# A change to a kernel

A Trainium2 kernel in Tile. Each change is traced through the code before it is run; then its result is given, and at the end why.

## The inputs

From the reference program:

~~~python
D_MODEL = 2048
BATCH = 1
SEQ = 512
DEPTH = 1
CHUNK = 64
Q_BLOCK = 2 * CHUNK
MIX_WIDTH = D_MODEL
ATTN_WIDTH = MIX_WIDTH // 2
ATTN_HEADS = 8
ATTN_HEAD_DIM = ATTN_WIDTH // ATTN_HEADS
LRU_WIDTH = MIX_WIDTH - ATTN_WIDTH
LRU_BLOCKS = 8
LRU_BLOCK_DIM = LRU_WIDTH // LRU_BLOCKS
CONV_WIDTH = 4
LRU_C = 8.0
OFF_Q = 0
OFF_K = OFF_Q + ATTN_WIDTH
OFF_V = OFF_K + ATTN_WIDTH
OFF_F = OFF_V + ATTN_WIDTH
OFF_LX = OFF_F + ATTN_HEADS
OFF_LY = OFF_LX + LRU_WIDTH
IN_COLS = OFF_LY + LRU_WIDTH
PEER_HEADS = 8
PEER_N_KEYS = 128
PEER_N_EXPERTS = PEER_N_KEYS * PEER_N_KEYS
PEER_QUERY_DIM = 256
PEER_HALF = PEER_QUERY_DIM // 2
PEER_TOPK = 16
PEER_TOKEN_BLOCK = 128
N_ADA = 6
EPS = 1e-6
kernel_name = 'hymba_fox_rglru_peer_adaln'
_drawn_inputs = setup_inputs
def setup_inputs(seed: int = 0) -> dict:
    key = jax.random.key(seed)
    ks = jax.random.split(key, 26)
    f32 = jnp.float32
    L, D = DEPTH, D_MODEL
    def nrm(k, shape, scale):
        return jax.random.normal(k, shape, f32) * scale
    a0 = jax.random.uniform(ks[12], (L, LRU_WIDTH), f32, 0.9, 0.999) ** (1.0 / LRU_C)
    return {
        'x': nrm(ks[0], (BATCH, SEQ, D), 1.0),
        'c': nrm(ks[1], (BATCH, D), 1.0),
        'w_ada': nrm(ks[2], (L, D, N_ADA * D), 0.5 * D ** -0.5),
        'b_ada': nrm(ks[3], (L, N_ADA * D), 0.01),
        'g_mix': 1.0 + nrm(ks[4], (L, D), 0.05),
        'w_in': nrm(ks[5], (L, D, IN_COLS), D ** -0.5),
        'b_f': jax.random.uniform(ks[6], (L, ATTN_HEADS), f32, 1.0, 4.0),
        'conv_w': nrm(ks[7], (L, CONV_WIDTH, LRU_WIDTH), CONV_WIDTH ** -0.5),
        'conv_b': nrm(ks[8], (L, LRU_WIDTH), 0.01),
        'lru_w_a': nrm(ks[9], (L, LRU_BLOCKS, LRU_BLOCK_DIM, LRU_BLOCK_DIM), LRU_BLOCK_DIM ** -0.5),
        'lru_b_a': nrm(ks[10], (L, LRU_WIDTH), 0.01),
        'lru_w_x': nrm(ks[11], (L, LRU_BLOCKS, LRU_BLOCK_DIM, LRU_BLOCK_DIM), LRU_BLOCK_DIM ** -0.5),
        'lru_b_x': nrm(ks[13], (L, LRU_WIDTH), 0.01),
        'lru_lambda': jnp.log(a0) - jnp.log1p(-a0),
        'g_attn_out': 1.0 + nrm(ks[14], (L, ATTN_WIDTH), 0.05),
        'g_lru_out': 1.0 + nrm(ks[15], (L, LRU_WIDTH), 0.05),
        'w_out': nrm(ks[16], (L, MIX_WIDTH, D), MIX_WIDTH ** -0.5),
        'g_ffn': 1.0 + nrm(ks[17], (L, D), 0.05),
        'peer_w_q': nrm(ks[18], (L, D, PEER_HEADS * PEER_QUERY_DIM), D ** -0.5),
        'peer_k1': nrm(ks[19], (L, PEER_HEADS, PEER_N_KEYS, PEER_HALF), PEER_HALF ** -0.5),
        'peer_k2': nrm(ks[20], (L, PEER_HEADS, PEER_N_KEYS, PEER_HALF), PEER_HALF ** -0.5),
        'peer_u': nrm(ks[21], (L, PEER_N_EXPERTS, D), D ** -0.5),
        'peer_v': nrm(ks[22], (L, PEER_N_EXPERTS, D), 1.0),
        'g_final': 1.0 + nrm(ks[23], (D,), 0.05),
    }
def setup_inputs(seed=0):
    import zlib
    import numpy as np
    out = dict(_drawn_inputs(seed))
    spreads = {}
    factors = {'conv_b': 3.893,
     'lru_b_a': 39.652,
     'lru_b_x': 8.0,
     'g_attn_out': 2.847,
     'g_lru_out': 2.672}
    for name, (base, spread) in spreads.items():
        noise = np.random.default_rng([zlib.crc32(name.encode()), seed]).standard_normal(out[name].shape)
        drawn = base * np.exp(spread * noise) if base else spread * noise
        out[name] = __import__('jax').numpy.asarray(drawn.astype(out[name].dtype))
    for name, factor in factors.items():
        out[name] = (out[name] * factor).astype(out[name].dtype)
    return out
~~~

## The kernel

This version passes the check below. Parts that the changes do not touch are left out, as marked.

~~~python
import math
from contextlib import ExitStack
import concourse.bass as bass
import concourse.tile as tile
from concourse import mybir
from concourse._compat import with_exitstack
F32 = mybir.dt.float32
F32R = mybir.dt.float32r
BF = mybir.dt.bfloat16
I32 = mybir.dt.int32
U32 = mybir.dt.uint32
AF = mybir.ActivationFunctionType
OP = mybir.AluOpType
AX = mybir.AxisListType
PSUM = bass.MemoryType.PSUM
DRAM = bass.MemoryType.DRAM
S, D, H = 512, 2048, 8
NT = S // 128
KC = D // 128
EPS = 1e-6
NB = 128
C = 8
# ... lines 23 to 29 stand in the diff
COLS = [("b_ada", 96), ("g_mix", 16), ("g_ffn", 16), ("g_attn_out", 8), ("g_lru_out", 8),
        ("conv_w", 32), ("conv_b", 8), ("lru_b_a", 8), ("lru_b_x", 8), ("lru_lambda", 8)]
COFF = {}
NCOL = 0
for _n, _w in COLS:
    COFF[_n] = NCOL
    NCOL += _w
# ... lines 37 to 44 stand in the diff
    V, A, PE, G = nc.vector, nc.scalar, nc.tensor, nc.gpsimd
    def pool(stack, name, bufs=1, **kw):
        return stack.enter_context(tc.tile_pool(name=name, bufs=bufs, reuse_waits="tile", **kw))
    const = pool(ctx, "const")
    raw = pool(ctx, "raw", 4)
    hl = pool(ctx, "hl", 3)
    dram = ctx.enter_context(tc.tile_pool(name="dram", bufs=1, space=DRAM))
    cols = const.tile([128, NCOL], F32, name="cols")
    nc.scalar.dma_start(cols, a["cols"])
    def col(n, i):
        return cols[:, COFF[n] + i:COFF[n] + i + 1]
    jp = const.tile([128, 128], I32, name="jp")
    G.iota(jp, pattern=[[1, 128]], base=0, channel_multiplier=-1)
    ident = const.tile([128, 128], F32, name="ident")
    V.tensor_scalar(ident, jp, 0.0, None, op0=OP.is_equal)
    identb = const.tile([128, 128], BF, name="identb")
    V.tensor_scalar(identb, jp, 0.0, None, op0=OP.is_equal)
    maskb = const.tile([128, 128], BF, name="maskb")
    V.tensor_scalar(maskb, jp, 0.0, -1e30, op0=OP.is_gt, op1=OP.mult)
    iota = const.tile([128, 128], F32, name="iota")
    G.iota(iota, pattern=[[1, 128]], base=0, channel_multiplier=0, allow_small_or_imprecise_dtypes=True)
    eps = const.tile([128, 1], F32, name="eps")
    V.memset(eps, EPS)
    ones = const.tile([128, 128], F32, name="ones")
    V.memset(ones, 1.0)
    def hilo(hi, lo, src):
        A.copy(hi, src)
        V.tensor_tensor(out=lo, in0=src, in1=hi, op=OP.subtract)
    def stream(src, n=1024):
        r = raw.tile([128, 1024], F32, name="raw")
        nc.sync.dma_start(r[:, :n], src)
        hi = hl.tile([128, 1024], F32R, name="shi")
        lo = hl.tile([128, 1024], F32R, name="slo")
        hilo(hi[:, :n], lo[:, :n], r[:, :n])
        return hi, lo
    def three(ah, al, bh, bl):
        return ((ah, bh), (ah, bl), (al, bh))
    def rstd(pool, ss, n, scale):
        v = pool.tile([128, 16], F32, name="rs", tag="rs", bufs=4)[:, :n]
        A.activation(v, ss, AF.Sqrt, bias=eps, scale=scale)
        V.reciprocal(v, v)
        return v
    mod = const.tile([128, 6, 16], F32, name="mod")
    b_ada = cols[:, COFF["b_ada"]:COFF["b_ada"] + 96].rearrange("p (s k) -> p s k", s=6)
    gsc = {0: const.tile([128, 16], F32, name="gs1"), 3: const.tile([128, 16], F32, name="gs2")}
    acc = const.tile([128, 6, 16, 2], F32, name="acc")
# ... lines 91 to 96 stand in the diff
    def htile():
        return ([hp.tile([128, S], F32R, name="hh", tag=f"hh{k}") for k in range(KC)],
# ... lines 99 to 111 stand in the diff
                                   op0=OP.mult, op1=OP.mult, accum_out=acc[:, s, k, half:half + 1])
        V.scalar_tensor_tensor(out=mod[:, s, k:k + 1], in0=acc[:, s, k, 0:1], scalar=acc[:, s, k, 1:2],
                               in1=b_ada[:, s, k:k + 1], op0=OP.add, op1=OP.add)
        if s in (1, 4):
            g = col("g_mix" if s == 1 else "g_ffn", k)
            V.scalar_tensor_tensor(out=gsc[s - 1][:, k:k + 1], in0=mod[:, s, k:k + 1], scalar=1.0, in1=g,
                                   op0=OP.add, op1=OP.mult)
    late_ada = [(s, k) for s in (2, 4, 3, 5) for k in range(16)]
    def some_ada(n):
# ... lines 121 to 130 stand in the diff
    nc.scalar.dma_start(wfr, a["w_f"])
# ... lines 132 to 140 stand in the diff
            xt = pro.tile([128, D], F32, name="xt", bufs=2)
            for half in range(2):
                nc.scalar.dma_start(xt[:, half * 1024:half * 1024 + 1024], a["x"][ts, half * 1024:half * 1024 + 1024])
            junk = pro.tile([128, D], BF, name="junk")
            ss = pro.tile([128, 1], F32, name="ss", bufs=4)
            A.activation(junk, xt, AF.Square, accum_out=ss)
# ... lines 147 to 158 stand in the diff
            ada(1, k)
            ada(0, k)
            A.activation(xT[:, k], xT[:, k], AF.Identity, bias=mod[:, 0, k:k + 1], scale=gsc[0][:, k:k + 1])
            A.copy(hh[k], xT[:, k])
            V.tensor_tensor(out=hlo[k], in0=xT[:, k], in1=hh[k], op=OP.subtract)
            wh, wl = stream(a["w_pro"][k], PRO * 128)
            for i, (l, r) in enumerate(three(wfh, wfl, hh[k], hlo[k])):
                PE.matmul(pf[:8], l[:, k * 8:k * 8 + 8], r, start=(k == 0 and i == 0), stop=(k == KC - 1 and i == 2))
            for j in range(PRO):
# ... lines 168 to 176 stand in the diff
    def whilo(src):
        hi, lo = wt(F32R), wt(F32R)
        hilo(hi, lo, src)
        return hi, lo
    def log1p_exp(y, p, n):
        mx = wt()[:p, :n]
        V.tensor_scalar(mx, y, 0.0, None, op0=OP.max)
        e = wt()[:p, :n]
        V.scalar_tensor_tensor(out=e, in0=mx, scalar=-2.0, in1=y, op0=OP.mult, op1=OP.add)
        A.activation(e, e, AF.Exp)
        d = wt()[:p, :n]
        V.tensor_scalar(d, e, 2.0, None, op0=OP.add)
        V.reciprocal(d, d)
        V.tensor_tensor(out=e, in0=e, in1=d, op=OP.mult)
        V.tensor_tensor(out=d, in0=e, in1=e, op=OP.mult)
        q = wt()[:p, :n]
        V.tensor_scalar(q, d, 1.0 / 15, None, op0=OP.mult)
        for k in (13, 11, 9, 7, 5, 3):
            V.scalar_tensor_tensor(out=q, in0=q, scalar=1.0 / k, in1=d, op0=OP.add, op1=OP.mult)
# ... lines 196 to 203 stand in the diff
            early[j] = wt()
# ... lines 205 to 221 stand in the diff
    lp = mc.tile([128, 2, 8], F32, name="lp")
# ... lines 223 to 229 stand in the diff
            for k8 in range(8):
                k = half * 8 + k8
                for i, (l, r) in enumerate(three(wh, wl, hh[k], hlo[k])):
                    PE.matmul(p, l[:, k8 * 128:k8 * 128 + 128], r, start=(k == 0 and i == 0),
                              stop=(k == KC - 1 and i == 2))
        return p
    scale = 128 ** -0.5
    sq = {}
    def square_sum(g, t):
        s = wt()
        A.activation(s, t, AF.Square)
        if g in sq:
            V.tensor_tensor(out=sq[g], in0=sq[g], in1=s, op=OP.add)
        else:
            sq[g] = mc.tile([128, 512], F32, name=f"sq{g}")
            V.tensor_copy(sq[g], s)
    mg = {}
    def head_kq(h):
        if 3 * h < PRO:
            return early[3 * h], early[3 * h + 1]
        k = whilo(proj(3 * h))
        some_ada(1)
        q = whilo(proj(3 * h + 1))
        some_ada(1)
        return k, q
    def head_v(h):
        if 3 * h < PRO:
            return early[3 * h + 2]
        vT = wt()
# ... lines 259 to 261 left out
    def softmax(h, kq):
        (kh, kl), (qh, ql) = kq
        P = []
# ... lines 265 to 268 left out
        for i in (3, 2, 1, 0):
            L = (i + 1) * 128
            sl = slice(i * 128, L)
# ... lines 272 to 278 left out
            st = wk.tile([128, 4], F32, name="st", tag="st", bufs=8)
# ... lines 280 to 287 left out
    def attend(h, P, vT):
# ... lines 289 to 291 left out
        vh, vl = whilo(p)
        po = bank()
        pieces = []
        for grp in ((0,), (1, 3), (2,)):
# ... lines 296 to 298 left out
            for k in grp:
                for i in range(k, NT):
                    PE.transpose(pt[:, off + (i - k) * 128:off + (i - k) * 128 + 128],
                                 P[i][:, k * 128:k * 128 + 128], ident)
                here.append((k, off))
                off += (NT - k) * 128
            ph, pl = wt(F32R), wt(F32R)
            hilo(ph[:, :off], pl[:, :off], pt[:, :off])
            pieces += [(k, o, ph, pl) for k, o in here]
        for m, (k, o, ph, pl) in enumerate(pieces):
            c0 = k * 128
            for n, (l, r) in enumerate(three(vh, vl, ph, pl)):
                PE.matmul(po[:, c0:], l[:, c0:c0 + 128], r[:, o:o + S - c0], start=(m == 0 and n == 0),
                          stop=(m == NT - 1 and n == 2))
        mg[h] = mp.tile([128, S], F32, name="mg", tag="m")
        A.copy(mg[h], po)
        square_sum(0, mg[h])
    prev = None
    for h in range(H):
        kq = head_kq(h)
        if prev is not None:
            attend(*prev)
        P = softmax(h, kq)
        prev = (h, P, head_v(h))
    def lru_a(b):
        gr = wk.tile([128, 256], F32, name="gr", tag="gr", bufs=1)
# ... lines 325 to 331 stand in the diff
        for j in (2, 1, 0):
            s = 3 - j
            V.scalar_tensor_tensor(out=xc[:, s:], in0=lx[:, :S - s], scalar=cw[j], in1=xc[:, s:],
                                   op0=OP.mult, op1=OP.add)
        some_ada(1)
        return xc, whilo(xc), gw
    def lru_gate(b, xc, xhl, gw):
        gp = []
        for g in range(2):
            p = bank()
            for n, (l, r) in enumerate(three(gw[:, g * 128:g * 128 + 128], gw[:, 256 + g * 128:384 + g * 128], *xhl)):
                PE.matmul(p, l, r, start=(n == 0), stop=(n == 2))
            gp.append(p)
        r_, i_ = wt(), wt()
        A.activation(r_, gp[0], AF.Sigmoid, bias=col("lru_b_a", b))
        A.activation(i_, gp[1], AF.Sigmoid, bias=col("lru_b_x", b))
        V.tensor_tensor(out=i_, in0=i_, in1=xc, op=OP.mult)
        th = wt()
        A.activation(th, r_, AF.Tanh, scale=lp[:, 0, b:b + 1])
        A.activation(r_, r_, AF.Exp, scale=lp[:, 1, b:b + 1])
        a2 = wt()
        A.activation(a2, r_, AF.Square)
        V.scalar_tensor_tensor(out=th, in0=a2, scalar=1.0, in1=th, op0=OP.add, op1=OP.mult)
        A.activation(th, th, AF.Sqrt)
        V.tensor_tensor(out=th, in0=th, in1=i_, op=OP.mult)
        hs = wt()
        V.tensor_tensor_scan(hs, r_, th, 0.0, op0=OP.mult, op1=OP.add)
        return hs
    def lru_out(b, hs, ly):
        ge = wt()
        A.activation(ge, ly, AF.Gelu_apprx_tanh)
# ... lines 363 to 390 stand in the diff
            for k in range(4):
                PE.transpose(p[:, k * 128:k * 128 + 128],
                             mod[:, s, q * 4 + k:q * 4 + k + 1].to_broadcast([128, 128]), ident)
            A.copy(tiles[q], p)
        return tiles
    some_ada(max(0, len(late_ada) - 16))
    ga1 = row_bcast([wt() for _ in range(4)], 2, bank)
# ... lines 398 to 404 stand in the diff
                k = k2 * 2 + j
                sl = slice(j * 512, j * 512 + 512)
                for t in range(NT):
                    ts = slice(t * 128, t * 128 + 128)
                    for i, (l, r) in enumerate(((mh[k], wh), (mh[k], wl), (ml[k], wh))):
                        PE.matmul(po[t], l[:, ts], r[:, sl], start=(k == 0 and i == 0), stop=(k == KC - 1 and i == 2))
            if q < 3:
                some_ada(1)
        for t in range(NT):
            xr = wt()
            nc.sync.dma_start(xr, a["x"][t * 128:t * 128 + 128, q * 512:q * 512 + 512])
            m = mp.tile([128, 512], F32, name="x1", tag="m")
            x1[t, q] = m
            V.tensor_tensor(out=m, in0=po[t], in1=ga1[q], op=OP.mult)
            V.tensor_tensor(out=m, in0=m, in1=xr, op=OP.add)
            nc.sync.dma_start(xspill[t, q], m)
            A.activation(xr, m, AF.Square, accum_out=ssq[:, t, q:q + 1])
    s4 = const.tile([128, NT], F32, name="s4")
# ... lines 423 to 439 stand in the diff
            for t in range(NT):
                w = wk2.tile([128, 512], F32, name="w2", tag="w2")
                V.tensor_scalar(w, x1[t, q], r4[:, t:t + 1], None, op0=OP.mult)
                xs.append(w)
            pr = bank()
            for k4 in range(4):
                k = q * 4 + k4
                p = bank()
                for t in range(NT):
# ... lines 449 to 461 stand in the diff
        s2 = pool.tile([128, n], F32, name=nm, bufs=2)
        V.match_replace(s2, vals[:, 0:8], src, -3e38)
        V.max(vals[:, 8:16], s2)
        V.max_index(idx[:, 8:16], vals[:, 8:16], s2)
    def topk_tiles(pool, n):
        return (pool.tile([128, 2, H, 16], F32, name="v12", bufs=n), pool.tile([128, 2, H, 16], U32, name="i12", bufs=n),
                pool.tile([128, H, 16], F32, name="vs", bufs=n), pool.tile([128, H, 16], U32, name="ic", bufs=n))
    def topk(pool, tt, h, s1, s2):
        v12, i12, vs, ic = tt
        top16(pool, v12[:, 0, h], i12[:, 0, h], s1, 128, "mr")
        top16(pool, v12[:, 1, h], i12[:, 1, h], s2, 128, "mr")
        cd = pool.tile([128, 16, 16], F32, name="cd", bufs=2)
        V.tensor_tensor(out=cd, in0=v12[:, 0, h, :, None].to_broadcast([128, 16, 16]),
                        in1=v12[:, 1, h, None, :].to_broadcast([128, 16, 16]), op=OP.add)
        top16(pool, vs[:, h], ic[:, h], cd.rearrange("p a b -> p (a b)"), 256, "mr2")
    io16 = iota[:, None, :16]
    def decode(pool, tt):
# ... lines 479 to 488 left out
        for half in range(2):
            eq = pool.tile([128, H * 16, 16], F32, name="eq")
            V.tensor_tensor(out=eq, in0=abf[:, half, :, None].to_broadcast([128, H * 16, 16]),
                            in1=io16.to_broadcast([128, H * 16, 16]), op=OP.is_equal)
            eq4 = eq.rearrange("p (h k) m -> p h k m", h=H)
            V.tensor_tensor(out=eq4, in0=eq4, in1=idf[:, half, :, None, :].to_broadcast([128, H, 16, 16]), op=OP.mult)
            V.tensor_reduce(se[:, half], eq4, axis=AX.X, op=OP.add)
        wv = pool.tile([128, H, 16], F32, name="wv")
        V.tensor_tensor(out=wv, in0=vs, in1=vs[:, :, 0:1].to_broadcast([128, H, 16]), op=OP.subtract)
        A.activation(wv, wv, AF.Exp)
        sm = pool.tile([128, H], F32, name="sm")
        V.tensor_reduce(sm, wv, axis=AX.X, op=OP.add)
        V.reciprocal(sm, sm)
        V.tensor_tensor(out=wv, in0=wv, in1=sm[:, :, None].to_broadcast([128, H, 16]), op=OP.mult)
        return se, wv
    tk = ExitStack()
    tp = pool(tk, "tp")
    tts = [topk_tiles(tp, ND) for t in range(ND)]
    for h in range(H):
        kr = tp.tile([128, 256], F32, name="kr", bufs=2)
        nc.sync.dma_start(kr, a["k12"][h])
        kh = tp.tile([128, 256], F32R, name="kh", bufs=2)
        kl = tp.tile([128, 256], F32R, name="kl", bufs=2)
# ... lines 512 to 527 stand in the diff
            p = bank()
            c0 = half * 128
            for t in range(NT):
                ts = slice(t * 128, t * 128 + 128)
                for i, (l, r) in enumerate(three(qh, ql, kh, kl)):
                    PE.matmul(p[:, ts], l[:, ts], r[:, c0:c0 + 128], start=(i == 0), stop=(i == 2))
            s = tp.tile([128, S], F32, name=f"sc{half}", bufs=2)
            A.copy(s, p)
            nc.sync.dma_start(sspill[:, half, h], s[:, :128])
            sc.append(s)
# ... lines 538 to 547 stand in the diff
                k = half * 8 + k8
                for i, (l, r) in enumerate(three(uh, ul, dh[k], dl[k])):
                    PE.matmul(p[:, :NDT], l[:, k8 * 128:k8 * 128 + 128], r, start=(k == 0 and i == 0),
                              stop=(k == KC - 1 and i == 2))
        ge = gelu_pool.tile([128, NDT], F32, name="ge")
        A.activation(ge, p[:, :NDT], AF.Gelu_apprx_tanh)
# ... lines 554 to 560 stand in the diff
        o = otp.tile([128, 3, 128], F32, name="oT", bufs=ND)
        for i, src in enumerate((se[:, 0], se[:, 1], wv)):
# ... lines 563 to 578 stand in the diff
                V.tensor_tensor(out=o1, in0=iota[:, None, :].to_broadcast([128, 4, 128]),
                                in1=oT[t][:, 0, t0:t0 + 4, None].to_broadcast([128, 4, 128]), op=OP.is_equal)
                for j in range(4):
                    tt = t0 + j
                    o2 = dz.tile([128, 128], F32, name="o2", bufs=6)
                    V.tensor_scalar(o2, iota, oT[t][:, 1, tt:tt + 1], oT[t][:, 2, tt:tt + 1], op0=OP.is_equal, op1=OP.mult)
# ... lines 585 to 603 stand in the diff
            nc.sync.dma_start(ge, gspill[b])
        else:
# ... lines 606 to 612 stand in the diff
        gh = gp.tile([128, NDT], F32R, name="gh")
        gl = gp.tile([128, NDT], F32R, name="gl")
# ... lines 615 to 621 stand in the diff
                gh, gl = GG[c * C + b2 * 2 + j]
                sl = slice(j * 512, j * 512 + 512)
                for t in range(ND):
                    ts = slice(t * 128, t * 128 + 128)
                    for i, (l, r) in enumerate(((gh, vh), (gh, vl), (gl, vh))):
                        PE.matmul(ys[t], l[:, ts], r[:, sl], start=(b2 == 0 and j == 0 and i == 0),
                                  stop=(b2 == C // 2 - 1 and j == 1 and i == 2))
                side.send(None)
        for t in range(ND):
            dst = y[:, t, q * 512:q * 512 + 512]
            if c == 0:
                V.tensor_copy(dst, ys[t])
# ... lines 634 to 639 stand in the diff
        with tc.tile_pool(name="tp0", bufs=1, reuse_waits="tile") as tp0:
            tt = topk_tiles(tp0, 1)
            yield
            for h in range(H):
                s12 = tp0.tile([128, 2, 128], F32, name="s12", bufs=2)
                nc.sync.dma_start(s12, sspill[:, :, h])
                topk(tp0, tt, h, s12[:, 0], s12[:, 1])
                yield
                yield
            se, wv = decode(tp0, tt)
            V.tensor_copy(ew, wv.rearrange("p h k -> p (h k)"))
            V.scalar_tensor_tensor(out=ei, in0=se[:, 0].rearrange("p h k -> p (h k)"), scalar=128.0,
# ... lines 652 to 657 stand in the diff
            r = gb.tile([128, D], F32, name="gr")
            G.indirect_dma_start(out=r, out_offset=None, in_=src,
                                 in_offset=bass.IndirectOffsetOnAxis(ap=ei[:, j:j + 1], axis=0))
            return r
        n = H * 16 // SG
        for g in range(n + 1):
            for s in range(SG):
                if g < n:
                    j = g * SG + s
                    r = fetch(a["u_rows"], j)
                    V.scalar_tensor_tensor(out=r, in0=r, scalar=1.0, in1=hrow, op0=OP.mult, op1=OP.mult,
                                           accum_out=dots[:, j:j + 1])
                    yield
                if g > 0:
                    j = (g - 1) * SG + s
                    r = fetch(a["v_rows"], j)
                    V.scalar_tensor_tensor(out=y0, in0=r, scalar=dots[:, j:j + 1], in1=y0, op0=OP.mult, op1=OP.add)
                    yield
            if g < n:
                sl = slice(g * SG, g * SG + SG)
                A.activation(dots[:, sl], dots[:, sl], AF.Gelu_apprx_tanh)
                V.tensor_tensor(out=dots[:, sl], in0=dots[:, sl], in1=ew[:, sl], op=OP.mult)
        while True:
            yield
    side0 = side_work()
    NSIDE = 1 + 2 * H + 1 + 2 * H * 16 + 8
    NPUMP = (NB // C - 1) * 4 * C
    class Side:
        def __init__(self):
            self.k = 0
            self.n = 0
        def send(self, _):
            self.k += 1
            while self.n * NPUMP < self.k * NSIDE:
                next(side0)
# ... lines 693 to 725 stand in the diff
    c = np.ascontiguousarray
    w_in = np.asarray(i["w_in"])[0]
    blocks = np.concatenate([w_in[:, :3072], w_in[:, 3080:]], axis=1).reshape(2, 8, 128, 40, 128)
    blocks = blocks[:, :, :, W_ORDER, :]
    pro = blocks[:, :, :, :PRO, :].reshape(16, 128, PRO * 128)
    rest = blocks[:, :, :, PRO:, :].transpose(3, 0, 2, 1, 4).reshape(40 - PRO, 2, 128, 1024)
    w_f = w_in[:, 3072:3080].reshape(16, 128, 8).transpose(1, 0, 2).reshape(128, 128)
    k12 = np.concatenate([np.asarray(i["peer_k1"])[0][:, None], np.asarray(i["peer_k2"])[0][:, None]], axis=1)
    k12 = k12.transpose(0, 3, 1, 2).reshape(8, 128, 256)
    wg = np.concatenate([np.asarray(i["lru_w_a"])[0][:, None], np.asarray(i["lru_w_x"])[0][:, None]], axis=1)
    wg = wg.transpose(0, 2, 1, 3).reshape(8, 128, 256)
    return {
        "cols": c(np.concatenate([colm(np.asarray(i[n])[0]) for n, _ in COLS], axis=1)),
# ... lines 739 to 741 left out
        "w_pro": c(pro),
        "w_in": c(rest),
        "w_f": c(w_f),
        "b_f": c(np.asarray(i["b_f"]).reshape(8, 1)),
# ... lines 746 to 750 left out
        "peer_v": c(np.asarray(i["peer_v"])[0].reshape(NB // 2, 2, 128, 4, 512).transpose(0, 3, 2, 1, 4).reshape(NB // 2, 4, 128, 1024)),
        "u_rows": c(np.asarray(i["peer_u"])[0]),
        "v_rows": c(np.asarray(i["peer_v"])[0]),
# ... lines 754 to 767 left out
~~~

## The check

Each version is built for the chip and then run in the instruction-level simulator with its race detector on. The run must end, and the outputs must be finite and agree with the reference within bounds. A version can fail by a data race, a semaphore race, a deadlock, NaN or inf, wrong values, a read of memory that it has not written, or a refusal by the build. The simulator fills memory that was never written with NaN and refuses most reads of bytes that still belong to an earlier tile. Tile gives a tile its slot at its first write; tiles of one tag take their slots in the order in which the code first writes them, while other ready work may be reordered; a deadlock over slots is found when the kernel is built.

## Change 1, to the kernel above

~~~diff
--- before.py
+++ after.py
@@ -23,7 +23,7 @@
 PRO = 6
 ND = 3
 NDT = ND * 128
-NPRE = 20
+NPRE = 40
 GBUF = 12
 GEB = 4
 GB = 3
@@ -37,8 +37,13 @@
 W_ORDER = []
 for _h in range(8):
     W_ORDER += [8 + _h, _h, 16 + _h]
-for _b in range(8):
-    W_ORDER += [24 + _b, 32 + _b]
+W_LRU = [24]
+for _b in range(1, 8):
+    W_LRU += [24 + _b, 32 + _b - 1]
+W_LRU.append(39)
+LX_AT = [W_LRU.index(24 + _b) for _b in range(8)]
+LY_AT = [W_LRU.index(32 + _b) for _b in range(8)]
+W_ORDER += W_LRU
 @with_exitstack
 def program(ctx: ExitStack, tc: tile.TileContext, a):
     nc = tc.nc
@@ -91,6 +96,7 @@
     wstage = dram.tile([ND, NB, 128, 128], F32, name="wd")
     xspill = dram.tile([NT, 4, 128, 512], F32, name="xspill")
     gspill = dram.tile([NPRE, 128, NDT], F32, name="gspill")
+    hspill = dram.tile([128, D], F32, name="hspill")
     sspill = dram.tile([128, 2, H, 128], F32, name="sspill")
     hps = ExitStack()
     hp = pool(hps, "hp", side="right")
@@ -99,13 +105,13 @@
                 [hp.tile([128, S], F32R, name="hlo", tag=f"hl{k}") for k in range(KC)])
     mix = ExitStack()
     silp = pool(mix, "silp")
-    araw = pool(mix, "araw", 3)
     sil = silp.tile([128, D], F32, name="sil")
     nc.scalar.dma_start(sil, bass.AP(tensor=a["c"].tensor, offset=a["c"].offset, ap=[[0, 128], [1, D]]))
     A.activation(sil, sil, AF.Silu)
+    araw, pro_pool = [None], [None]
     def ada(s, k):
         for half in range(2):
-            r = araw.tile([128, 1024], F32, name="araw")
+            r = araw[0].tile([128, 1024], F32, name="araw", bufs=7 if araw[0] is pro_pool[0] else None)
             n0 = (s * 16 + k) * 128
             nc.sync.dma_start(r, a["w_ada"][n0:n0 + 128, half * 1024:half * 1024 + 1024])
             V.scalar_tensor_tensor(out=r, in0=r, scalar=1.0, in1=sil[:, half * 1024:half * 1024 + 1024],
@@ -121,10 +127,11 @@
         for _ in range(n):
             if late_ada:
                 ada(*late_ada.pop(0))
-    pss = ExitStack()
-    ps = pool(pss, "ps", 8, space=PSUM)
+    ps = pool(ctx, "ps", 6, space=PSUM)
     def bank():
         return ps.tile([128, 512], F32, name="ps", tag="ps")
+    def pbank():
+        return ps.tile([128, 512], F32, name="pj", tag="pj", bufs=2)
     hh, hlo = htile()
     pacc = {}
     wfr = const.tile([128, 128], F32, name="wfr")
@@ -132,9 +139,10 @@
     wfh = const.tile([128, 128], F32R, name="wfh")
     wfl = const.tile([128, 128], F32R, name="wfl")
     hilo(wfh, wfl, wfr)
-    bf_col = const.tile([8, 1], F32, name="bf")
-    nc.scalar.dma_start(bf_col, a["b_f"])
+    bf_row = const.tile([128, 8], F32, name="bf")
+    nc.scalar.dma_start(bf_row, bass.AP(tensor=a["b_f"].tensor, offset=a["b_f"].offset, ap=[[0, 128], [1, 8]]))
     with tc.tile_pool(name="pro", bufs=1, reuse_waits="tile") as pro:
+        araw[0] = pro_pool[0] = pro
         xT = pro.tile([128, KC, S], F32, name="xT")
         for t in range(NT):
             ts = slice(t * 128, t * 128 + 128)
@@ -147,12 +155,12 @@
             r = rstd(pro, ss, 1, 1.0 / D)
             A.activation(xt, xt, AF.Copy, scale=r)
             for k4 in range(4):
-                p = bank()
+                p = pbank()
                 for k in range(4):
                     kk = k4 * 4 + k
                     PE.transpose(p[:, k * 128:k * 128 + 128], xt[:, kk * 128:kk * 128 + 128], ident)
                 A.copy(xT[:, k4 * 4:k4 * 4 + 4, ts], p.rearrange("p (k t) -> p k t", k=4))
-        pf = bank()
+        pf = pbank()
         for j in range(PRO):
             pacc[j] = bank()
         for k in range(KC):
@@ -168,9 +176,10 @@
                 for i, (l, r) in enumerate(three(wh, wl, hh[k], hlo[k])):
                     PE.matmul(pacc[j], l[:, j * 128:j * 128 + 128], r, start=(k == 0 and i == 0),
                               stop=(k == KC - 1 and i == 2))
+    araw[0] = pool(mix, "araw", 3)
     mp = pool(mix, "mp", 16)
     work = ExitStack()
-    wk = pool(work, "wk", 18)
+    wk = pool(work, "wk", 17)
     mc = pool(work, "mc")
     def wt(dt=F32):
         return wk.tile([128, 512], dt, name="w" if dt == F32 else "wr", tag="w")
@@ -196,8 +205,26 @@
         V.scalar_tensor_tensor(out=q, in0=q, scalar=1.0, in1=e, op0=OP.add, op1=OP.mult)
         V.scalar_tensor_tensor(out=q, in0=q, scalar=2.0, in1=mx, op0=OP.mult, op1=OP.add)
         return q
-    ny = wt()[:8]
-    V.tensor_scalar(ny, pf[:8], bf_col, -1.0, op0=OP.add, op1=OP.mult)
+    fs = wt()[:8]
+    A.copy(fs, pf[:8])
+    p = bank()
+    for t in range(NT):
+        PE.transpose(p[:, t * 8:t * 8 + 8], fs[:, t * 128:t * 128 + 128], ident[:8, :8])
+    ny = wt()[:, :32]
+    V.scalar_tensor_tensor(out=ny.rearrange("p (t h) -> p t h", t=NT), in0=p[:, :32].rearrange("p (t h) -> p t h", t=NT),
+                           scalar=-1.0, in1=bf_row[:, None, :].to_broadcast([128, NT, 8]), op0=OP.mult, op1=OP.subtract)
+    sp = log1p_exp(ny, 128, 32)
+    V.tensor_scalar(sp, sp, math.sqrt(128.0), None, op0=OP.mult)
+    p = bank()
+    for t in range(NT):
+        PE.transpose(p[:8, t * 128:t * 128 + 128], sp[:, t * 8:t * 8 + 8], ident)
+    cum = wt()[:8]
+    V.tensor_tensor_scan(cum, ones[:8, :1].to_broadcast([8, 512]), p[:8], 0.0, op0=OP.mult, op1=OP.add)
+    cumh = mc.tile([8, 512], F32R, name="cumh")
+    cuml = mc.tile([8, 512], F32R, name="cuml")
+    hilo(cumh, cuml, cum)
+    sel = mc.tile([8, 8], F32R, name="sel")
+    V.tensor_copy(sel, ident[:8, :8])
     early = {}
     for j in range(PRO):
         if j % 3 == 2:
@@ -205,17 +232,6 @@
             A.copy(early[j], pacc[j])
         else:
             early[j] = whilo(pacc[j])
-    sp = log1p_exp(ny, 8, 512)
-    V.tensor_scalar(sp, sp, math.sqrt(128.0), None, op0=OP.mult)
-    cum = wt()[:8]
-    one8 = wt()[:8]
-    V.memset(one8, 1.0)
-    V.tensor_tensor_scan(cum, one8, sp, 0.0, op0=OP.mult, op1=OP.add)
-    cumh = mc.tile([8, 512], F32R, name="cumh")
-    cuml = mc.tile([8, 512], F32R, name="cuml")
-    hilo(cumh, cuml, cum)
-    sel = mc.tile([8, 8], F32R, name="sel")
-    V.tensor_copy(sel, ident[:8, :8])
     nlam = wt()[:, :8]
     V.tensor_scalar(nlam, cols[:, COFF["lru_lambda"]:COFF["lru_lambda"] + 8], -1.0, None, op0=OP.mult)
     spl = log1p_exp(nlam, 128, 8)
@@ -223,7 +239,7 @@
     V.tensor_scalar(lp[:, 0], spl, 8.0, None, op0=OP.mult)
     V.tensor_scalar(lp[:, 1], spl, -8.0, None, op0=OP.mult)
     def proj(j):
-        p = bank()
+        p = pbank()
         b = j - PRO
         for half in range(2):
             wh, wl = stream(a["w_in"][b, half])
@@ -325,7 +341,7 @@
         nc.sync.dma_start(gr, a["w_gate"][b])
         gw = wt(F32R)
         hilo(gw[:, :256], gw[:, 256:], gr)
-        lx = proj(24 + 2 * b)
+        lx = proj(24 + LX_AT[b])
         xc = wt()
         cw = [col("conv_w", j * 8 + b) for j in range(4)]
         V.tensor_scalar(xc, lx, cw[3], col("conv_b", b), op0=OP.mult, op1=OP.add)
@@ -363,28 +379,40 @@
         mg[8 + b] = mp.tile([128, S], F32, name="mg", tag="m")
         V.tensor_tensor(out=mg[8 + b], in0=hs, in1=ge, op=OP.mult)
         square_sum(1, mg[8 + b])
+    def normalize(g, nm):
+        p = bank()
+        for t in range(NT):
+            PE.matmul(p[:, t:t + 1], sq[g][:, t * 128:t * 128 + 128], ones[:, :1], start=True, stop=True)
+        r = rstd(wk, p[:, :NT], NT, 1.0 / 1024)
+        p = bank()
+        for t in range(NT):
+            PE.transpose(p[:, t * 128:t * 128 + 128], r[:, t:t + 1].to_broadcast([128, 128]), ident)
+        rb = wt()
+        A.copy(rb, p)
+        for b in range(8):
+            k = g * 8 + b
+            V.scalar_tensor_tensor(out=mg[k], in0=mg[k], scalar=col(nm, b), in1=rb, op0=OP.mult, op1=OP.mult)
+    hs = {}
+    def lru_y(b):
+        ly = proj(24 + LY_AT[b])
+        some_ada(1)
+        lru_out(b, hs[b], ly)
     for b in range(8):
         x = lru_a(b)
         if prev is not None:
             attend(*prev)
             prev = None
-        hs = lru_gate(b, *x)
-        ly = proj(25 + 2 * b)
-        some_ada(1)
-        lru_out(b, hs, ly)
+            normalize(0, "g_attn_out")
+        hs[b] = lru_gate(b, *x)
+        if b > 0:
+            lru_y(b - 1)
+    lru_y(7)
     mh, ml = htile()
-    def normalize(g, nm):
-        p = bank()
-        PE.matmul(p, ones, sq[g], start=True, stop=True)
-        r = wt()
-        A.activation(r, p, AF.Sqrt, bias=eps, scale=1.0 / 1024)
-        V.reciprocal(r, r)
-        for b in range(8):
-            k = g * 8 + b
-            V.scalar_tensor_tensor(out=mg[k], in0=mg[k], scalar=col(nm, b), in1=r, op0=OP.mult, op1=OP.mult)
-            hilo(mh[k], ml[k], mg[k])
-    normalize(0, "g_attn_out")
+    for k in range(8):
+        hilo(mh[k], ml[k], mg[k])
     normalize(1, "g_lru_out")
+    for k in range(8, 16):
+        hilo(mh[k], ml[k], mg[k])
     def row_bcast(tiles, s, bank):
         for q in range(4):
             p = bank()
@@ -398,7 +426,7 @@
     x1 = {}
     ssq = const.tile([128, NT, 4], F32, name="ssq")
     for q in range(4):
-        po = [bank() for _ in range(NT)]
+        po = [bank(), bank(), bank(), pbank()]
         for k2 in range(KC // 2):
             wh, wl = stream(a["w_out"][q, k2])
             for j in range(2):
@@ -423,17 +451,7 @@
     V.tensor_reduce(s4, ssq, axis=AX.X, op=OP.add)
     r4 = rstd(const, s4, NT, 1.0 / D)
     work.close()
-    hps.close()
-    ffn = ExitStack()
-    h2p = pool(ffn, "h2p", side="right")
-    late = pool(ffn, "late", side="right")
-    h2gs = ExitStack()
-    h2gp = pool(h2gs, "h2gp", side="right")
-    dh = [h2p.tile([128, NDT], F32R, name="dh", tag=f"dh{k}") for k in range(KC)]
-    dl = [h2p.tile([128, NDT], F32R, name="dl", tag=f"dl{k}") for k in range(KC)]
-    gh2 = [h2gp.tile([128, 128], F32R, name="gh2", tag=f"gh{k}") for k in range(KC)]
-    gl2 = [h2gp.tile([128, 128], F32R, name="gl2", tag=f"gl{k}") for k in range(KC)]
-    hrow = late.tile([128, D], F32, name="hrow")
+    wh2, wl2 = htile()
     with tc.tile_pool(name="wk2", bufs=12, reuse_waits="tile") as wk2:
         for q in range(4):
             xs = []
@@ -449,13 +467,17 @@
                     PE.transpose(p[:, t * 128:t * 128 + 128], xs[t][:, k4 * 128:k4 * 128 + 128], ident)
                 f = wk2.tile([128, 512], F32, name="w2", tag="w2")
                 A.activation(f, p, AF.Identity, bias=mod[:, 3, k:k + 1], scale=gsc[3][:, k:k + 1])
-                V.tensor_copy(dh[k], f[:, 128:])
-                V.tensor_tensor(out=dl[k], in0=f[:, 128:], in1=dh[k], op=OP.subtract)
-                A.copy(gh2[k], f[:, :128])
-                V.tensor_tensor(out=gl2[k], in0=f[:, :128], in1=gh2[k], op=OP.subtract)
+                V.tensor_copy(wh2[k], f)
+                V.tensor_tensor(out=wl2[k], in0=f, in1=wh2[k], op=OP.subtract)
                 PE.transpose(pr[:, k4 * 128:k4 * 128 + 128], f[:, :128], ident)
-            A.copy(hrow[:, q * 512:q * 512 + 512], pr)
+            hr = wk2.tile([128, 512], F32, name="w2", tag="w2")
+            A.copy(hr, pr)
+            nc.sync.dma_start(hspill[:, q * 512:q * 512 + 512], hr)
     mix.close()
+    ffn = ExitStack()
+    h2p = pool(ffn, "h2p")
+    dh = [h2p.tile([128, NDT], F32R, name="dh", tag=f"dh{k}") for k in range(KC)]
+    dl = [h2p.tile([128, NDT], F32R, name="dl", tag=f"dl{k}") for k in range(KC)]
     def top16(pool, vals, idx, src, n, nm):
         V.max(vals[:, 0:8], src)
         V.max_index(idx[:, 0:8], vals[:, 0:8], src)
@@ -512,16 +534,14 @@
         hilo(kh, kl, kr)
         sc = []
         for half in range(2):
-            p = bank()
+            p = pbank()
             for hv in range(2):
                 wh, wl = stream(a["w_q"][h * 2 + half, hv])
                 for k8 in range(8):
                     k = hv * 8 + k8
-                    ws = slice(k8 * 128, k8 * 128 + 128)
-                    for i, (l, r, r2) in enumerate(((wh, dh[k], gh2[k]), (wh, dl[k], gl2[k]), (wl, dh[k], gh2[k]))):
-                        st, sp_ = k == 0 and i == 0, k == KC - 1 and i == 2
-                        PE.matmul(p[:, 128:], l[:, ws], r, start=st, stop=sp_)
-                        PE.matmul(p[:, :128], l[:, ws], r2, start=False, stop=sp_, skip_group_check=True)
+                    for i, (l, r) in enumerate(three(wh, wl, wh2[k], wl2[k])):
+                        PE.matmul(p, l[:, k8 * 128:k8 * 128 + 128], r, start=(k == 0 and i == 0),
+                                  stop=(k == KC - 1 and i == 2))
             qh = tp.tile([128, S], F32R, name="qh", bufs=2)
             ql = tp.tile([128, S], F32R, name="ql", bufs=2)
             hilo(qh, ql, p)
@@ -538,10 +558,13 @@
         for t in range(ND):
             ts = slice((t + 1) * 128, (t + 2) * 128)
             topk(tp, tts[t], h, sc[0][:, ts], sc[1][:, ts])
-    h2gs.close()
+        for k in range(2 * h, 2 * h + 2):
+            A.copy(dh[k], wh2[k][:, 128:])
+            A.copy(dl[k], wl2[k][:, 128:])
+    hps.close()
     GG = {}
-    def ustage(b, bank, gelu_pool):
-        p = bank()
+    def ustage(b, gelu_pool):
+        p = pbank()
         for half in range(2):
             uh, ul = stream(a["peer_u"][b, half])
             for k8 in range(8):
@@ -554,7 +577,14 @@
         return ge
     ots = ExitStack()
     otp = pool(ots, "otp", side="right")
+    gq = pool(ots, "gq", 2, side="right")
     oT = []
+    pre = [0]
+    def ahead(frac):
+        while pre[0] < min(NPRE, NPRE * frac):
+            ge = ustage(pre[0], gq)
+            nc.sync.dma_start(gspill[pre[0]], ge)
+            pre[0] += 1
     for t in range(ND):
         se, wv = decode(tp, tts[t])
         p = bank()
@@ -563,16 +593,13 @@
             PE.transpose(p[:, i * 128:i * 128 + 128], src.rearrange("p h k -> p (h k)"), ident)
         A.copy(o, p[:, :384].rearrange("p (i t) -> p i t", i=3))
         oT.append(o)
+        ahead((t + 1) * 0.07)
     tk.close()
-    pre = 0
-    with tc.tile_pool(name="dz", bufs=1, reuse_waits="tile") as dz, tc.tile_pool(name="gq", bufs=2, reuse_waits="tile") as gq:
+    with tc.tile_pool(name="dz", bufs=1, reuse_waits="tile") as dz:
         for t in range(ND):
             ws = dz.tile([128, NB, 128], F32, name="ws")
             for t4 in range(32):
-                if (t * 32 + t4) * NPRE >= pre * 32 * ND and pre < NPRE:
-                    ge = ustage(pre, bank, gq)
-                    nc.sync.dma_start(gspill[pre], ge)
-                    pre += 1
+                ahead(0.21 + 0.65 * (t * 32 + t4) / (32 * ND))
                 p = bank()
                 o1 = dz.tile([128, 4, 128], F32, name="o1", bufs=2)
                 t0 = t4 * 4
@@ -585,19 +612,15 @@
                     PE.matmul(p[:, j * 128:j * 128 + 128], o2, o1[:, j], start=True, stop=True)
                 A.copy(ws[:, :, t0:t0 + 4].rearrange("p i t -> p t i"), p.rearrange("p (t i) -> p t i", t=4))
             nc.sync.dma_start(wstage[t].rearrange("i p t -> p i t"), ws)
+        ahead(1)
     ots.close()
-    pss.close()
     dn = ExitStack()
     yp = pool(dn, "yp")
     gp = pool(dn, "gp", GBUF)
     wp = pool(dn, "wp", 2)
-    pA = pool(dn, "pA", 2, space=PSUM)
-    pY = pool(dn, "pY", 6, space=PSUM)
     y = yp.tile([128, ND, D], F32, name="y")
     y0 = yp.tile([128, D], F32, name="y0")
     V.memset(y0, 0.0)
-    def pa_bank():
-        return pA.tile([128, 512], F32, name="pa")
     def gtile(b):
         if b < NPRE:
             ge = wp.tile([128, NDT], F32, name="ge", bufs=GEB)
@@ -606,7 +629,7 @@
             class P:
                 def tile(self, *a_, **k_):
                     return wp.tile(*a_, bufs=GEB, **k_)
-            ge = ustage(b, pa_bank, P())
+            ge = ustage(b, P())
         w = wp.tile([128, ND, 128], F32, name="w")
         nc.sync.dma_start(w, wstage[:, b].rearrange("t p c -> p t c"))
         V.tensor_tensor(out=ge, in0=ge, in1=w.rearrange("p t c -> p (t c)"), op=OP.mult)
@@ -615,7 +638,7 @@
         hilo(gh, gl, ge)
         GG[b] = (gh, gl)
     def vstage(c, q):
-        ys = [pY.tile([128, 512], F32, name="py") for _ in range(ND)]
+        ys = [bank() for _ in range(ND)]
         for b2 in range(C // 2):
             vh, vl = stream(a["peer_v"][c * C // 2 + b2, q])
             for j in range(2):
@@ -634,6 +657,7 @@
             else:
                 V.tensor_tensor(out=dst, in0=dst, in1=ys[t], op=OP.add)
     sides = ExitStack()
+    late = pool(sides, "late")
     def side_work():
         ew = late.tile([128, H * 16], F32, name="ew")
         ei = late.tile([128, H * 16], I32, name="ei")
@@ -652,6 +676,8 @@
                                    in1=se[:, 1].rearrange("p h k -> p (h k)"), op0=OP.mult, op1=OP.add)
             yield
         gb = pool(sides, "gb", GB)
+        hrow = late.tile([128, D], F32, name="hrow")
+        nc.sync.dma_start(hrow, hspill)
         dots = late.tile([128, H * 16], F32, name="dots")
         SG = 8
         def fetch(src, j):
@@ -693,33 +719,80 @@
                 self.n += 1
     side = Side()
     NCH = NB // C
+    ssf = const.tile([128, NT, 4], F32, name="ssf")
     for b in range(C):
         gtile(b)
-    for c in range(NCH):
+    for c in range(NCH - 1):
         for q in range(4):
-            if c + 1 < NCH:
-                for b in range((c + 1) * C + q * C // 4, (c + 1) * C + (q + 1) * C // 4):
-                    gtile(b)
+            for b in range((c + 1) * C + q * C // 4, (c + 1) * C + (q + 1) * C // 4):
+                gtile(b)
             vstage(c, q)
+    while side.n < NSIDE:
+        side.n += 1
+        next(side0)
     sides.close()
-    ffn.close()
-    fin = pool(dn, "fin", side="right")
-    ga2 = row_bcast([fin.tile([128, 512], F32, name="ga", bufs=4) for _ in range(4)], 5, pa_bank)
+    fin = pool(dn, "fin")
+    ga2 = row_bcast([fin.tile([128, 512], F32, name="ga", bufs=4) for _ in range(4)], 5, pbank)
     gf = fin.tile([128, D], F32, name="gf")
     nc.scalar.dma_start(gf, bass.AP(tensor=a["g_final"].tensor, offset=a["g_final"].offset, ap=[[0, 128], [1, D]]))
-    for t in range(NT):
-        yt = y0 if t == 0 else y[:, t - 1, :]
-        xr = fin.tile([128, D], F32, name="xr", bufs=2)
-        for q in range(4):
-            nc.scalar.dma_start(xr[:, q * 512:q * 512 + 512], xspill[t, q])
-            V.tensor_tensor(out=yt[:, q * 512:q * 512 + 512], in0=yt[:, q * 512:q * 512 + 512], in1=ga2[q], op=OP.mult)
-        V.tensor_tensor(out=yt, in0=yt, in1=xr, op=OP.add)
-        ss = fin.tile([128, 1], F32, name="fss", bufs=2)
-        A.activation(xr, yt, AF.Square, accum_out=ss)
+    def pre_out(t, q, yq):
+        xr = fin.tile([128, 512], F32, name="xr", bufs=4)
+        nc.sync.dma_start(xr, xspill[t, q])
+        V.tensor_tensor(out=yq, in0=yq, in1=ga2[q], op=OP.mult)
+        V.tensor_tensor(out=yq, in0=yq, in1=xr, op=OP.add)
+        return xr
+    def post_out(t, q, yq, junk):
+        A.activation(junk, yq, AF.Square, accum_out=ssf[:, t, q:q + 1])
+        V.tensor_tensor(out=yq, in0=yq, in1=gf[:, q * 512:q * 512 + 512], op=OP.mult)
+    def write_out(t, yt):
+        ss = fin.tile([128, 1], F32, name="fss", bufs=4)
+        V.tensor_reduce(ss, ssf[:, t], axis=AX.X, op=OP.add)
         r = rstd(fin, ss, 1, 1.0 / D)
-        V.scalar_tensor_tensor(out=yt, in0=yt, scalar=r, in1=gf, op0=OP.mult, op1=OP.mult)
-        nc.sync.dma_start(a["out"][0, t * 128:t * 128 + 128, :], yt)
+        for half in range(2):
+            hs_ = slice(half * 1024, half * 1024 + 1024)
+            if half:
+                A.activation(yt[:, hs_], yt[:, hs_], AF.Copy, scale=r)
+            else:
+                V.tensor_scalar(yt[:, hs_], yt[:, hs_], r, None, op0=OP.mult)
+            nc.sync.dma_start(a["out"][0, t * 128:t * 128 + 128, hs_], yt[:, hs_])
+    c = NCH - 1
+    for q in range(4):
+        qs = slice(q * 512, q * 512 + 512)
+        jk = [pre_out(t + 1, q, y[:, t, qs]) for t in range(ND)]
+        ys = [bank() for _ in range(ND)]
+        tiles = [(c * C + b2 * 2 + j, b2, j) for b2 in range(C // 2) for j in range(2)]
+        vv = {}
+        def mm(t, b, b2, j):
+            if b2 not in vv:
+                vv[b2] = stream(a["peer_v"][c * C // 2 + b2, q])
+            vh, vl = vv[b2]
+            gh, gl = GG[b]
+            sl = slice(j * 512, j * 512 + 512)
+            ts = slice(t * 128, t * 128 + 128)
+            for i, (l, r) in enumerate(((gh, vh), (gh, vl), (gl, vh))):
+                PE.matmul(ys[t], l[:, ts], r[:, sl], start=(b2 == 0 and j == 0 and i == 0),
+                          stop=(b2 == C // 2 - 1 and j == 1 and i == 2))
+        cut = 4 if q == 3 else 8
+        for u in tiles[:cut]:
+            for t in range(ND):
+                mm(t, *u)
+        for t in range(ND):
+            for u in tiles[cut:]:
+                mm(t, *u)
+        for t in range(ND):
+            yq = y[:, t, qs]
+            xr = jk[t]
+            V.tensor_tensor(out=xr, in0=ys[t], in1=ga2[q], op=OP.mult)
+            V.tensor_tensor(out=yq, in0=yq, in1=xr, op=OP.add)
+            post_out(t + 1, q, yq, xr)
+            if q == 3:
+                write_out(t + 1, y[:, t, :])
+        yq = y0[:, qs]
+        post_out(0, q, yq, pre_out(0, q, yq))
+        if q == 3:
+            write_out(0, y0)
     dn.close()
+    ffn.close()
 def layouts(i, np):
     def colm(v):
         return np.asarray(v).reshape(-1, 128).T
~~~

### Trace

**1. The diff, hunk by hunk.**
- `NPRE` goes from 20 to 40, so `gspill` grows. `W_ORDER` for the LRU blocks becomes `W_LRU`, with `LX_AT` and `LY_AT`.
- `hspill` is new in DRAM. `araw` tiles come from `pro` (bufs=7) first, later from `mix`.
- PSUM: tag `ps` falls from 8 to 6 slots. Tag `pj` has 2, taken by `pbank()`.
- `bf_col` becomes `bf_row`, broadcast to [128, 8].
- In the prologue, `p` and `pf` move to `pbank()`. `pacc` stays on `bank()`.
- `wk` falls from 18 to 17 slots.
- The forget-gate softplus is computed on 32 columns through two transposes, and stands before `early`.
- `proj` uses `pj`. The LRU loop is skewed by one, and `normalize` works on columns.
- FFN: full-width `wh2`/`wl2` replace `gh2`/`gl2`. `dh`/`dl` are copied out later.
- `ahead` spreads `ustage`. `pA`/`pY` disappear, `late` moves left, and the last chunk is written out by hand.

**2. Weight order.** `W_LRU` = 24; 25,32; 26,33; ...; 31,38; 39, which is 16 entries. `LX_AT` = 0,1,3,...,13 and `LY_AT` = 2,4,...,14,15. `proj(24 + LX_AT[b])` subtracts PRO=6, matching `rest`. For b=1, position 25 holds block 25, and `LY_AT[0]`=2 gives position 26, block 32. The indices agree.

**3. Prologue banks.** `pbank()` serves the 16 transposed groups, each released by `A.copy(xT...)`, and then `pf` takes one `pj` slot. The line `for j in range(PRO): pacc[j] = bank()` makes six `ps` tiles. Nothing earlier uses `ps`, so pacc[0..5] occupy all six slots from their first matmuls at k=0. Total: 6 + 2 = 8 banks, so PSUM space is sufficient.

**4. Who releases a `pacc` slot?** The readers of pacc[j] as data are only in the `early` loop: `A.copy(early[j], pacc[j])` for j=2,5 and `whilo(pacc[j])` for the others. That loop now stands after the new forget-gate block.

**5. The new block, traced by tag.**
- `fs = wt()[:8]; A.copy(fs, pf[:8])` is w tile 1 and reads `pj`, so it can run.
- `p = bank()` is the seventh `ps` tile. Its first write is `PE.transpose(p[:, t * 8:t * 8 + 8], fs...)` at t=0. It needs a slot, and all six belong to pacc[0..5].
- `ny = wt()[:, :32]` is w tile 2. Its first write reads `p[:, :32]`.
- `log1p_exp(ny, 128, 32)` makes mx, e, d, q, which are w tiles 3 to 6, all descending from ny.
- A second `p = bank()` is the eighth `ps` tile. `cum = wt()[:8]` is w tile 7.
- `early[0] = whilo(pacc[0])` makes w tiles 8 and 9.

**6. Can the scheduler hoist early[0] ahead of the transpose?** Its data is ready once the k=15 matmuls end, and `wk` has 17 slots with one used, so neither data nor capacity blocks it. But its outputs carry `tag="w"`, the same as ny: `wt` gives F32 and F32R tiles different names and one tag. Tiles of one tag are first written in code order. Tile 8 therefore waits behind tile 2, tile 2 waits for the seventh `ps` tile, that tile waits for a pacc slot, and the first pacc slot waits for tiles 8 and 9. early[2], the only single copy in the first three, is also a w tile and comes later still. This is a closed cycle.

**7. Was the cycle there before?** The old `ny` read `pf[:8]` directly with no new bank, and `early` came before `sp`, whose scan used no PSUM. With eight banks, pf and six pacc left one spare. The new code has a free `pj` slot at this point, but both tiles ask `bank()`, so that slot does not help.

**8. Arithmetic of the block.** ny = p·(−1) − b_f, equal to −(f+b). The layout is t-major, h-minor, and `sp[:, t * 8:t * 8 + 8]` transposes to [8,128] at columns t·128. The scan has one PSUM input and one SBUF broadcast input. The values would be right if the block were reached.

**9. LRU skew and normalisation.** `hs[b]` precedes `lru_y(b - 1)`, and `lru_y(7)` closes the set. `normalize(0)` follows `attend(7)`, so sq[0] is whole. `mh, ml = htile()` is written after the last `proj`. The column sums land in p[:, t], one group after another, each one complete before the next begins. No fault shows.

**10. Space while `tp` and `hp` are open.** In bytes:
- raw 16384, hl 24576, hp 65536, h2p 49152, which make 155648
- const about 6700
- tp visible: top-k sets 9216, keys 6144, qh/ql 8192, scores 8192, cd 2048, mr 1024, mr2 2048, eq 8192, and se, abf, idf, wv, sm about 3616, which make 48672

The total is about 211020 against about 208 KiB (the Trainium skill's SBUF page). Roughly 1.9 KiB remains for the decode tiles on lines left out, so this stays open but does not clearly overflow.

**11. Late phase.** `side.send` runs 15·4·8 = 480 times, equal to NPUMP, so n reaches 282 before `sides.close()`. The side work needs 274 yields. `hrow` is loaded from `hspill` before its first use in dots. For gtile, at most four blocked tiles hold `ge` and GEB is 4. In the last chunk with q=3, cut=4 keeps b2=2 and 3 live across t, two of three `shi` slots. The y quarters are multiplied by ga2 before the last sums, which are themselves multiplied by ga2. All of these close.

**12. Forecast.** The certain fault is the one in steps 5 and 6. A seventh `ps` tile is demanded while six pacc tiles hold every slot, and their release is queued behind it in tag `w`. It holds on every schedule that keeps tag order, and the build would meet it as a slot deadlock. The narrow space sum is the second risk. The expectation is a deadlock.

Verdict before the run: it deadlocks (chance of passing: 14 in 100).

### Result

The version deadlocked.

~~~text
DeadlockException: Deadlock detected!
Tile gr_3383 (needed by I-3384, InstDMACopy from kernel.py::341) is waiting for a slot of tag 'gr' (without tag= or offset=, a tile's tag is its name) of pool 'wk' (bufs=1); all of that tag's slots are held by gr_3202.
Tile ps_1025 (needed by I-1026, InstMatmult from kernel.py::212) is waiting for a slot of tag 'ps' (without tag= or offset=, a tile's tag is its name) of pool 'ps' (bufs=6); all of that tag's slots are held by ps_284, ps_285, ps_286, ps_287, ps_288, ps_289.
Tile pj_1526 (needed by I-1533, InstMatmult from kernel.py::249) is waiting for a slot of tag 'pj' (without tag= or offset=, a tile's tag is its name) of pool 'ps' (bufs=2); all of that tag's slots are held by pj_1274, pj_1346.
Tile shi_1628 (needed by I-1630, InstTensorCopy from kernel.py::76) is waiting for a slot of tag 'shi' (without tag= or offset=, a tile's tag is its name) of pool 'hl' (bufs=3); all of that tag's slots are held by shi_1529, shi_1559, shi_1598.
Tile raw_1878 (needed by I-1879, InstDMACopy from kernel.py::80) is waiting for a slot of tag 'raw' (without tag= or offset=, a tile's tag is its name) of pool 'raw' (bufs=4); all of that tag's slots are held by raw_1626, raw_1668, raw_1698, raw_1848.
If the tiles on a line above must be live at the same time, raise bufs= for their tag or give some of them another tag.
  line 837, in kernel: with tile.TileContext(nc, schedule_with_timeline_sim=True) as tc:
~~~

## Trying a fix

Step 6 found the cycle: `ps_1025`, first written by the matmult at line 212, is step 5's seventh `ps` tile, and `ps_284` to `ps_289` are the six `pacc` tiles. The `gr`, `pj`, `shi` and `raw` lines queue behind it. Both forget-gate banks need the `pj` tag.

~~~diff
--- before.py
+++ after.py
@@ -208,5 +208,5 @@
     fs = wt()[:8]
     A.copy(fs, pf[:8])
-    p = bank()
+    p = pbank()
     for t in range(NT):
         PE.transpose(p[:, t * 8:t * 8 + 8], fs[:, t * 128:t * 128 + 128], ident[:8, :8])
@@ -216,5 +216,5 @@
     sp = log1p_exp(ny, 128, 32)
     V.tensor_scalar(sp, sp, math.sqrt(128.0), None, op0=OP.mult)
-    p = bank()
+    p = pbank()
     for t in range(NT):
         PE.transpose(p[:8, t * 128:t * 128 + 128], sp[:, t * 8:t * 8 + 8], ident)
~~~

`fs` releases `pf`, `ny` releases the first new `pj` tile and the scan the second, so no `pacc` slot is needed before `early`. Two `pj` slots suffice because every reader precedes the later projections. The patch adds no space. What remains is what the deadlock hid: 17 `w` slots through the attention heads, whose left-out lines cannot be counted. Chance of passing: 77 in 100.

The patched version passed the check.

The run confirms that moving both forget-gate tiles to `pj` lets the build finish and the check pass; the patched version was not run on a chip. The patch cures the fault for the check and keeps the whole change; only the tag of two short-lived tiles differs. "Both forget-gate banks need the `pj` tag" is too strong: by the code, moving the `early` loop ahead of `fs` should also open the cycle, which no run tested.

## Why change 1 failed

The rule that decides the case is the stated one for slots: tiles of one tag are first written in code order, and a slot is freed only after the last use of its tile. A reader that frees a slot must therefore not write a tile that stands, in its own tag, behind something that needs that slot. In the earlier kernel `ny` read `pf` directly, so no new bank stood before `early`, and one of the eight was spare.

On a chip. The build stops while the instructions are being ordered, so no program exists and nothing reaches a chip.

The trace in hindsight. The forecast was right, and by the real cause. Steps 4 to 6 decided it. The recount agrees: w tile 1 is `fs`, 2 `ny`, 3 to 6 `log1p_exp`, 7 `cum`, 8 and 9 `early[0]`; 480 sends, 282 and 274 side steps, 211020 bytes. Step 10 rested on left-out decode lines and stayed open. The patched version keeps those lines and pools, so its pass settles the space doubt, and it bears out the conclusions of steps 2, 8, 9 and 11 for the check.

To carry over. When long-lived tiles hold every slot of a tag, in PSUM or in SBUF, and code stands ahead of the reads that free them, check whether that code asks for another tile of the tag, and whether the destination tag of those reads puts them behind a tile that depends on it.
